# A change to a kernel

A Trainium2 kernel in raw Bass. Each change is traced through the code before it is run; then its result is given, and at the end why.

## The inputs

From the reference program:

~~~python
D_MODEL = 1024
BATCH = 1
SEQ = 256
DEPTH = 2
GRID_W = 64
CTX_LEN = 256
NORM_EPS = 1e-6
ROPE_THETA = 10000.0
Q_BLOCK = 128
GDN_HEADS = 8
GDN_DK = 64
GDN_DV = 64
GDN_CONV = 5
GDN_CHUNK = 64
GDN_QK_W = GDN_HEADS * GDN_DK
GDN_V_W = GDN_HEADS * GDN_DV
MLA_HEADS = 8
MLA_NOPE = 64
MLA_ROPE = 32
MLA_V = 64
MLA_Q_LORA = 256
MLA_KV_LORA = 128
NA_HEADS = 8
NA_DIM = 64
NA_WIN_H = 8
NA_WIN_W = 16
NA_W = NA_HEADS * NA_DIM
GQA_HEADS = 8
GQA_KV_HEADS = 2
GQA_DIM = 64
D_FF = -(-(8 * D_MODEL) // (3 * 256)) * 256
EVEN_SPLITS = (2 * GDN_QK_W + GDN_V_W, GDN_V_W, 2 * GDN_HEADS, 2 * GDN_HEADS, MLA_Q_LORA, MLA_KV_LORA, MLA_ROPE)
ODD_SPLITS = (NA_W, NA_W, NA_W, GQA_HEADS * GQA_DIM, GQA_KV_HEADS * GQA_DIM, GQA_KV_HEADS * GQA_DIM)
IN_EVEN = sum(EVEN_SPLITS)
IN_ODD = sum(ODD_SPLITS)
MIX_EVEN = GDN_V_W + MLA_HEADS * MLA_V
MIX_ODD = NA_W + GQA_HEADS * GQA_DIM
N_EVEN = (DEPTH + 1) // 2
N_ODD = DEPTH // 2
HEAD_DIM = 64
ATTN_WIDTH = D_MODEL // 2
KV_HEADS = 2
def setup_inputs(seed=0):
    out = dict(first_inputs(seed))
    for name, value in second_inputs(seed + 1).items():
        if name != "x":
            out[name + "_2"] = value
    return out
def setup_inputs(seed=0):
    import zlib
    import numpy as np
    out = dict(_drawn_inputs(seed))
    spreads = {}
    factors = {'mla_q_norm': 4.703,
     'mla_kv_norm': 2.98,
     'na_rpb': 12.351,
     'gqa_q_norm': 4.458,
     'gqa_k_norm': 4.477,
     'conv_ln_b_2': 4.665,
     'gdn_out_norm': 2.921}
    for name, (base, spread) in spreads.items():
        noise = np.random.default_rng([zlib.crc32(name.encode()), seed]).standard_normal(out[name].shape)
        drawn = base * np.exp(spread * noise) if base else spread * noise
        out[name] = jnp.asarray(drawn.astype(out[name].dtype))
    for name, factor in factors.items():
        out[name] = (out[name] * factor).astype(out[name].dtype)
    return out
~~~

## The kernel

This version passes the check below. Parts that the changes do not touch are left out, as marked.

~~~python
from contextlib import ExitStack
import concourse.bass as bass
from concourse import mybir
import numpy as np
F32 = mybir.dt.float32
I32 = mybir.dt.int32
ALU = mybir.AluOpType
ACT = mybir.ActivationFunctionType
AX = mybir.AxisListType.X
P = 128
D = 1024
KT = D // P
S = 256
T2 = 2 * S
GRID = 64
FF = 2816
FF2 = 4096
NEG = -1.0e30
TAKEN = -3.0e38
CHUNK = 64
HEADS = 8
TOPK = S // 4
CB = 16
RING = 5
EPS = 1e-6
LN_EPS = 1e-5
CONV = 31
def columns(width, start=0):
    return [list(range(start + P * i, start + P * (i + 1))) for i in range(width // P)]
EVEN_ODD = [0, 2, 4, 6, 1, 3, 5, 7]
def even_in_columns():
    ab = [[2048 + 8 * i + h for i in range(4) for h in EVEN_ODD] + [-1] * 32 + list(range(2464, 2496)) + [-1] * 32]
    return columns(2048) + ab + columns(256, 2080) + columns(128, 2336)
def paired(start):
    return [list(range(start + 64 * i, start + 64 * i + 64)) + list(range(start + 64 * (i + 4), start + 64 * (i + 4) + 64))
            for i in range(4)]
def pack_tiles(w, tiles, rows=None):
    rows = np.arange(w.shape[0]) if rows is None else rows
    out = []
    for t in tiles:
        t = np.array(t)
        b = np.zeros((len(rows), P), np.float32)
        b[:, t >= 0] = w[rows][:, t[t >= 0]]
        out.append(b.reshape(-1, P, P))
    return np.concatenate(out)
def pack_rows(w, tiles):
    b = pack_tiles(w, tiles)
    n = len(tiles)
    return np.ascontiguousarray(b.reshape(n, -1, P, P).transpose(1, 0, 2, 3)).reshape(-1, P, P)
def interleaved(a, b, k):
    return np.concatenate([a.reshape(-1, 1, k, P, P), b.reshape(-1, 1, k, P, P)], 1).reshape(-1, P, P)
def weight_blocks(x):
# ... lines 53 to 62 left out
    for i in range(2):
        if i == 1:
# ... lines 65 to 70 left out
            out.append(pack_rows(w, columns(128, 2176)))
            rows = np.concatenate([np.arange(512)] + [np.array(t) for t in paired(512)])
            out.append(pack_tiles(x["w_out_odd"][0], columns(D), rows))
        out.append(interleaved(pack_tiles(x["w_ffn_gate"][i], columns(FF)), pack_tiles(x["w_ffn_up"][i], columns(FF)), KT))
        out.append(pack_tiles(x["w_ffn_down"][i], columns(D)))
    for i in range(2):
# ... lines 77 to 90 left out
        out.append(np.stack([pool[:P, :P], pool[P:, P:]]))
        rows = np.concatenate([np.array(t) for t in paired(0)] + [np.arange(512, 1024)])
        out.append(pack_tiles(x["w_out_2"][i], columns(D), rows))
        out.append(pack_tiles(x["w_up_2"][i], columns(FF2)))
        out.append(pack_tiles(x["w_down_2"][i], columns(D)))
# ... lines 96 to 98 left out
def rotation(width, dims, start):
    r = np.zeros((P, P), np.float32)
    for b in range(0, P, width):
        for j in range(dims // 2):
            if b + start + dims <= P:
                r[b + start + dims // 2 + j, b + start + j] = -1.0
                r[b + start + j, b + start + dims // 2 + j] = 1.0
    return r
def axial(dims, theta=10000.0):
    t = np.arange(S)
    n = dims // 4
    inv = (np.float32(theta) ** (-np.arange(n, dtype=np.float32) / np.float32(n))).astype(np.float32)
    ang = np.concatenate([(t // GRID).astype(np.float32)[:, None] * inv, (t % GRID).astype(np.float32)[:, None] * inv], -1)
    return np.cos(ang).T.astype(np.float32), np.sin(ang).T.astype(np.float32)
# ... lines 113 to 156 left out
def layout(sizes):
    at, out = 0, {}
    for name, n in sizes.items():
        out[name] = (at, n)
        at += n
    return out, at
VECTOR_SIZES = {
# ... lines 164 to 169 left out
    def cols(a):
        return np.ascontiguousarray(np.moveaxis(a.reshape(a.shape[:-1] + (-1, P)), -1, 0)).reshape(P, -1)
    def twice(a):
        return np.concatenate([a.reshape(-1, 1)] * 2)
# ... lines 174 to 187 left out
    def __init__(self, sem):
        self.sem, self.n = sem, 0
    def reserve(self, k):
        b = self.n
        self.n += k
        return b
def need(eng, deps):
    for sig, count in deps:
        if count > 0:
            eng.wait_ge(sig.sem, count)
class Plan:
    ENGINES = ("sync", "gpsimd", "scalar", "vector", "tensor")
    def __init__(self, nc, ctx, const_at, vector_at, n_blocks):
# ... lines 201 to 204 left out
        self.free = 0
        self.const = self.sbuf("constants", sum(n for _, n in const_at.values()))
        self.vec = self.sbuf("vector_params", sum(n for _, n in vector_at.values()))
        self.ring = self.sbuf("weight_ring", RING * CB * P).rearrange("p (r n) -> p r n", r=RING)
        self.psum = ctx.enter_context(nc.psum_tensor("banks", [P, 8, 512], F32))
# ... lines 210 to 214 left out
    def sbuf(self, name, n, dt=F32):
        return self.ctx.enter_context(self.nc.sbuf_tensor(name, [P, n], dt))[:, :]
    def counter(self, name):
        if name not in self.counters:
            self.counters[name] = Counter(self.ctx.enter_context(self.nc.semaphore(name)))
        return self.counters[name]
    def c(self, name):
        at, n = self.const_at[name]
        return self.const[:, at:at + n]
    def v(self, name):
        at, n = self.vector_at[name]
        return self.vec[:, at:at + n]
    def bank(self, n, width=512):
        return self.psum[:, n, 0:width]
    def next_blocks(self, n, done):
        first = self.taken
        self.taken += n
        for c in range(first // CB, self.taken // CB + 1):
            self.last_use[c] = done
        return first
    def block(self, i, n=1):
        return self.ring[:, i // CB % RING, i % CB * P:(i % CB + n) * P]
    def arrived(self, pe, i):
        c = i // CB
        if c > self.seen_chunk:
            pe.wait_ge(self.chunk_arrived[c % RING].sem, 16 * (c // RING + 1))
            self.seen_chunk = c
    def add(self, **programs):
        self.programs.append(programs)
    def in_turn(self, eng, name):
        sig = self.steps[name]
        def step(ins):
            sig.n += 1
            ins.then_inc(sig.sem, 1)
            eng.wait_ge(sig.sem, sig.n)
            return ins
        return step
def matmul_stage(K, n_m, n_k, rhs, T, evac, deps, who=None, k_ready=None, rows=None, banks=(0, 1, 2, 3), squares=False):
    who = who or (lambda m: "scalar")
    made, out = K.counter("products"), {e: K.counter(f"taken_out_by_{e}") for e in ("scalar", "vector")}
    b = made.reserve(n_m)
    after = []
# ... lines 257 to 264 left out
    def sum_squares(dve):
        for m in range(1, n_m):
            dve.wait_ge(scalar_out.sem, after[m][1])
            if m > 1:
                dve.wait_ge(added.sem, sb + m - 1)
            dve.tensor_tensor(out=K.sums[:, 0:T], in0=K.sums[:, 0:T], in1=K.square[:, m % 2, 0:T], op=ALU.add).then_inc(added.sem, 1)
    def square(act, m, ps):
        if m >= 3:
            act.wait_ge(added.sem, sb + m - 2)
        return act.activation(K.square[:, m % 2, 0:T] if m else K.sums[:, 0:T], ps, ACT.Square)
    def tensor(pe):
        need(pe, deps)
        for m in range(n_m):
            if m >= nb:
                need(pe, [after[m - nb]])
            lo, hi = rows(m) if rows else (0, P)
            for k in range(n_k):
                if m == 0 and k_ready:
                    need(pe, k_ready(k))
                K.arrived(pe, first[m] + k)
                mm = pe.matmul(K.psum[lo:hi, banks[m % nb], 0:T], K.block(first[m] + k)[:, lo:hi], rhs(k), start=(k == 0), stop=(k == n_k - 1))
            mm.then_inc(made.sem, 1)
    def taker(mine):
        def program(eng):
            for m in range(n_m):
                if who(m) == mine:
                    lo, hi = rows(m) if rows else (0, P)
                    eng.wait_ge(made.sem, b + m + 1)
                    ins = evac(eng, m, K.psum[lo:hi, banks[m % nb], 0:T])
                    if squares:
                        ins = square(eng, m, K.psum[lo:hi, banks[m % nb], 0:T])
                    ins.then_inc(out[mine].sem, 1)
        return program
    K.add(tensor=tensor, scalar=taker("scalar"), vector=sum_squares if squares else taker("vector"))
# ... lines 299 to 304 left out
def token_stage(K, n_k, width, lhs, n_t, evac, deps, banks=(0, 1, 2, 3)):
# ... lines 306 to 309 left out
    def tensor(pe):
        need(pe, deps)
        for k in range(n_k):
            K.arrived(pe, first + k * n)
            for t in range(n_t):
                mm = pe.matmul(K.bank(banks[t], width), lhs(k, t), K.block(first + k * n, n)[:, 0:width], start=(k == 0), stop=(k == n_k - 1))
        mm.then_inc(made.sem, 1)
    def scalar(act):
        act.wait_ge(made.sem, b + 1)
        for t in range(n_t):
            evac(act, t, K.bank(banks[t], width)).then_inc(out.sem, 1)
    K.add(tensor=tensor, scalar=scalar)
    return [(out, e + n_t)]
def scale_stage(K, groups, T, lhs, scale, apply, deps, eps="eps", n_apply=None, src_ready=None, sums=None):
# ... lines 324 to 327 left out
    def scalar(act):
        need(act, deps)
        i = 0 if sums is None else 1
        for g, tiles in enumerate(groups):
            for t, src in enumerate(tiles if sums is None else []):
                if src_ready:
                    need(act, src_ready(t))
                if i >= K.n_square:
                    act.wait_ge(summed.sem, su + i - K.n_square + 1)
                act.activation(K.square[:, i % K.n_square, 0:T], src, ACT.Square).then_inc(squared.sem, 1)
                i += 1
            act.wait_ge(summed.sem, su + i)
# ... lines 340 to 355 left out
    def vector(dve):
        step = K.in_turn(dve, "vector")
        for g in range(len(groups)):
            dve.wait_ge(rooted.sem, ro + g + 1)
            r = K.inverse[:, g % 2, 0:T]
            step(dve.reciprocal(r, K.root[:, g % 2, 0:T]))
            apply(dve, g, r, lambda ins: ins.then_inc(applied.sem, 1))
    K.add(scalar=scalar, tensor=tensor, vector=vector)
    return applied, ap, [(applied, ap + (n_apply or len(groups)))]
def modulated_norm(K, h, T, lo, gain, shift, out, deps, src_ready=None):
    shifted = K.counter("shifted")
    b = shifted.reserve(KT)
    halves = range(lo // S, 2) if T == T2 or lo else range(2)
    def apply(dve, g, r, emit):
        for k in range(KT):
            for hf in halves:
                o = hf * S - lo
                ins = dve.scalar_tensor_tensor(out=out[:, k, o:o + S], in0=h[:, k, hf * S:hf * S + S], scalar=gain(k, hf), in1=r[:, o:o + S], op0=ALU.mult, op1=ALU.mult)
            emit(ins)
    applied, ap, ready = scale_stage(K, [[h[:, k, lo:lo + T] for k in range(KT)]], T, K.c("ones"), 1.0 / D, apply, deps, n_apply=KT, src_ready=src_ready)
    if shift is None:
        return (lambda k: [(applied, ap + k + 1)]), ready
    def scalar(act):
        for k in range(KT):
            act.wait_ge(applied.sem, ap + k + 1)
            for hf in halves:
                o = hf * S - lo
                ins = act.activation(out[:, k, o:o + S], out[:, k, o:o + S], ACT.Identity, bias=shift(k, hf))
            ins.then_inc(shifted.sem, 1)
    K.add(scalar=scalar)
    return (lambda k: [(shifted, b + k + 1)]), [(shifted, b + KT)]
def residual(K, h, T, lo, y, gain, deps):
    halves = range(lo // S, 2)
    def apply(dve, g, r, emit):
        marks = K.steps["vector"]
        for k in range(KT + 1):
            if k < KT:
                for hf in halves:
                    o = hf * S - lo
                    ins = dve.scalar_tensor_tensor(out=y[:, k, o:o + S], in0=y[:, k, o:o + S], scalar=gain(k, hf), in1=r[:, o:o + S], op0=ALU.mult, op1=ALU.mult)
                ins.then_inc(marks.sem, 1)
                marks.n += 1
            if k:
                dve.wait_ge(marks.sem, marks.n - (k < KT))
                emit(dve.tensor_tensor(out=h[:, k - 1, lo:lo + T], in0=h[:, k - 1, lo:lo + T], in1=y[:, k - 1, 0:T], op=ALU.add))
    applied, ap, ready = scale_stage(K, [[y[:, k, 0:T] for k in range(KT)]], T, K.c("ones"), 1.0 / D, apply, deps, n_apply=KT, sums=K.sums[:, 0:T])
    return ready, lambda k: [(applied, ap + k + 1)]
class Modulation:
    def __init__(self, K, layer, n, silu, mod, product_bank, turned_bank):
        self.K, self.layer, self.n, self.silu, self.mod = K, layer, n, silu, mod
        self.banks = product_bank, turned_bank
        self.sig = [K.counter(x) for x in ("mod_product", "mod_kept", "mod_turned", "mod_added")]
        self.at = [x.reserve(1) for x in self.sig]
        self.first = K.next_blocks(4 * KT, (self.sig[0], self.at[0] + 1))
        self.row = K.root[:, self.at[0] % 2, :]
    def after(self, i):
        return [(self.sig[i], self.at[i] + 1)]
    def product(self, pe):
        need(pe, self.K.silu_ready)
        for k in range(KT):
            self.K.arrived(pe, self.first + 4 * k)
            mm = pe.matmul(self.K.bank(self.banks[0]), self.silu[:, k, :], self.K.block(self.first + 4 * k, 4), start=(k == 0), stop=(k == KT - 1))
        mm.then_inc(self.sig[0].sem, 1)
    def keep(self, act):
        if self.at[2] >= 2:
            act.wait_ge(self.sig[2].sem, self.at[2] - 1)
        need(act, self.after(0))
        act.activation(self.row, self.K.bank(self.banks[0]), ACT.Copy).then_inc(self.sig[1].sem, 1)
    def turn(self, pe):
        need(pe, self.after(1))
        for j in range(4):
            mm = pe.transpose(self.K.bank(self.banks[1])[:, j * P:j * P + P], self.row[:, j * P:j * P + P], self.K.c("ident"))
        mm.then_inc(self.sig[2].sem, 1)
    def add(self, dve):
        need(dve, self.after(2))
        bias = self.K.v("b_mod").rearrange("p (l m) -> p l m", l=2)[:, self.layer, 4 * self.n:4 * self.n + 4]
        two = self.K.bank(self.banks[1]).rearrange("p (j c x) -> p j c x", j=4, c=2)[:, :, :, 0]
        dve.tensor_tensor(out=self.mod[:, self.layer, 4 * self.n:4 * self.n + 4, :], in0=two, in1=bc(bias, 2, 2), op=ALU.add).then_inc(self.sig[3].sem, 1)
def modulation_stage(K, chunks):
    def tensor(pe):
        for i, c in enumerate(chunks):
            if i >= 2:
                need(pe, chunks[i - 2].after(1))
            c.product(pe)
            if i:
                if i >= 3:
                    need(pe, chunks[i - 3].after(3))
                chunks[i - 1].turn(pe)
        need(pe, chunks[-3].after(3))
        chunks[-1].turn(pe)
    def scalar(act):
        for c in chunks:
            c.keep(act)
    def vector(dve):
        for c in chunks:
            c.add(dve)
    K.add(tensor=tensor, scalar=scalar, vector=vector)
    return chunks[-1].after(3)
def gain_stage(K, deps, todo):
    sig = K.counter("gains")
    b = sig.reserve(1)
    def vector(dve):
        need(dve, deps)
        todo(dve, K.in_turn(dve, "vector")).then_inc(sig.sem, 1)
    K.add(vector=vector)
    return [(sig, b + 1)]
def attention_stage(K, units, length, n_q, scale, q, k, values, bias, out, deps, buf, place="ident"):
    nk = length // P
    scored, maxed, probed, turned, turned_out, weighed, normed = (K.counter(n) for n in ("scores", "maxima", "probabilities", "turned", "turned_out", "weighed", "normalised"))
    n = units * n_q
    sc, mx, pr, tu, to = (s.reserve(n) for s in (scored, maxed, probed, turned, turned_out))
    we, no = weighed.reserve(units), normed.reserve(units)
    prob, probT, small, rec = buf
    def tensor(pe):
        need(pe, deps)
        def score(i):
            u, t = divmod(i, n_q)
            if i >= 2:
                pe.wait_ge(probed.sem, pr + i - 1)
            ps = K.bank(i % 2, length)
            b = bias(u, t) if bias else None
            mm = pe.matmul(ps, q(u, t), k(u), start=True, stop=b is None)
            if b is not None:
                w = b.shape[-1]
                mm = pe.matmul(ps[:, length - w:length], K.c(place), b, start=False, stop=True)
            mm.then_inc(scored.sem, 1)
        def turn(i):
            pe.wait_ge(probed.sem, pr + i + 1)
            if i >= 2:
                pe.wait_ge(turned_out.sem, to + i - 1)
            for kt in range(nk):
                mm = pe.transpose(K.bank(2 + i % 2)[:, kt * P:kt * P + P], prob[:, i % 2, kt * P:kt * P + P], K.c("ident"))
            mm.then_inc(turned.sem, 1)
        def weigh(u):
            pe.wait_ge(turned_out.sem, to + (u + 1) * n_q)
            if u >= 2:
                pe.wait_ge(normed.sem, no + u - 1)
            for kt in range(nk):
                mm = pe.matmul(K.bank(4 + u % 2, n_q * P), values(u, kt), probT[:, u % 2, kt, 0:n_q * P], start=(kt == 0), stop=(kt == nk - 1))
            mm.then_inc(weighed.sem, 1)
        for i in range(n + 3):
            if i < n:
                score(i)
            if 1 <= i <= n:
                turn(i - 1)
            if i >= 3 and (i - 3) % n_q == n_q - 1:
                weigh((i - 3) // n_q)
    def scalar(act):
        for i in range(n + 1):
            if i < n:
                act.wait_ge(maxed.sem, mx + i + 1)
                if i >= 2:
                    act.wait_ge(turned.sem, tu + i - 1)
                act.activation(prob[:, i % 2, 0:length], K.bank(i % 2, length), ACT.Exp, bias=small[:, 2 + i % 2:3 + i % 2], scale=scale).then_inc(probed.sem, 1)
            if i >= 1:
                j = i - 1
                u, t = divmod(j, n_q)
                act.wait_ge(turned.sem, tu + j + 1)
                if u >= 2 and t == 0:
                    act.wait_ge(weighed.sem, we + u - 1)
                act.activation(probT[:, u % 2, 0:nk, t * P:t * P + P], K.bank(2 + j % 2, length).rearrange("p (k n) -> p k n", k=nk), ACT.Copy).then_inc(turned_out.sem, 1)
    def vector(dve):
        step = K.in_turn(dve, "vector")
        def normalise(u):
            dve.wait_ge(weighed.sem, we + u + 1)
            p = 64 * (u % 2)
            ps = K.bank(4 + u % 2, n_q * P)
            step(dve.reciprocal(rec[p:p + 64, 0:n_q * P], ps[64 - p:128 - p, :]))
            dve.tensor_tensor(out=out(u), in0=ps[p:p + 64, :], in1=rec[p:p + 64, 0:n_q * P], op=ALU.mult).then_inc(normed.sem, 1)
# ... lines 525 to 533 left out
    K.add(tensor=tensor, scalar=scalar, vector=vector)
# ... lines 535 to 539 left out
    def tensor(pe):
        need(pe, deps)
        for i, (x, lo, hi, *_) in enumerate(items):
            if i >= 2:
                pe.wait_ge(done.sem, e + i - 1)
            pe.matmul(K.psum[lo:hi, 4 + i % 2, 0:T], rot[lo:hi, lo:hi], x, start=True, stop=True).then_inc(turned.sem, 1)
    def vector(dve):
        step = K.in_turn(dve, "vector")
        need(dve, deps)
        for i, (x, lo, hi, cos, sin, out) in enumerate(items):
            dve.wait_ge(turned.sem, b + i + 1)
            dve.tensor_tensor(out=tmp[lo:hi, 0, 0:T], in0=K.psum[lo:hi, 4 + i % 2, 0:T], in1=sin, op=ALU.mult)
            step(dve.tensor_tensor(out=tmp[lo:hi, 1, 0:T], in0=x, in1=cos, op=ALU.mult))
            ins = dve.tensor_tensor(out=out, in0=tmp[lo:hi, 0, 0:T], in1=tmp[lo:hi, 1, 0:T], op=ALU.add)
            ins.then_inc(done.sem, 1)
            if i < n - 1:
                dve.wait_ge(done.sem, e + i + 1)
    K.add(tensor=tensor, vector=vector)
    return [(done, e + n)]
def feed_forward(K, u, T, n_f, hidden, tmp, y, deps, k_ready, meanwhile=None):
# ... lines 560 to 564 left out
    def tensor(pe):
        need(pe, deps)
        for i in range(2 * n_f):
            if i >= 4:
                pe.wait_ge(mixed.sem, h + i // 2 - 1)
            for k in range(KT):
                if i == 0:
                    need(pe, k_ready(k))
                K.arrived(pe, first[i] + k)
                mm = pe.matmul(K.bank(i % 4, T), K.block(first[i] + k), u[:, k, 0:T], start=(k == 0), stop=(k == KT - 1))
            mm.then_inc(made.sem, 1)
    def scalar(act):
        for f in range(n_f):
            act.wait_ge(made.sem, b + 2 * f + 1)
            if f >= 2:
                act.wait_ge(mixed.sem, h + f - 1)
            act.activation(tmp[:, f % 2, 0:T], K.bank(2 * f % 4, T), ACT.Silu).then_inc(gated.sem, 1)
    def vector(dve):
        for f in range(n_f):
            dve.wait_ge(gated.sem, g + f + 1)
            dve.wait_ge(made.sem, b + 2 * f + 2)
            dve.tensor_tensor(out=hidden[:, f, 0:T], in0=K.bank((2 * f + 1) % 4, T), in1=tmp[:, f % 2, 0:T], op=ALU.mult).then_inc(mixed.sem, 1)
    K.add(tensor=tensor, scalar=scalar, vector=vector)
# ... lines 588 to 593 left out
    def __init__(self, *regions):
        self.regions = [[r, 0] for r in regions]
    def get(self, *shape):
        n = int(np.prod(shape))
        for r in self.regions:
            if r[1] + n <= r[0].shape[-1]:
                ap = r[0][:, r[1]:r[1] + n]
                r[1] += n
                if len(shape) == 1:
                    return ap
                names = "abcd"[:len(shape)]
                return ap.rearrange(f"p ({' '.join(names)}) -> p {' '.join(names)}", **{x: y for x, y in zip(names, shape)})
        raise ValueError(f"no room for {shape}: {[(r[0].shape, r[1]) for r in self.regions]}")
def bc(ap, axis, n):
    ap = ap.unsqueeze(axis)
    return ap.to_broadcast([n if i == axis else s for i, s in enumerate(ap.shape)])
def gate_stage(K, u, rows2, kpe, G, deps, k_ready):
    made, out, at_act, at_dve, done = (K.counter(n) for n in ("gate_products", "gate_out", "gate_scalar", "gate_vector", "gates_ready"))
# ... lines 612 to 664 left out
    K.add(tensor=tensor, vector=vector, scalar=scalar)
    return [(out, o + 1), (done, rd + 1), (at_act, sa + 5)]
def turn_stage(K, src, dst, deps):
    turned, out = K.counter("turned_tiles"), K.counter("turned_tiles_out")
    b, e = turned.reserve(4), out.reserve(4)
    def tensor(pe):
        need(pe, deps)
        for t in range(4):
            if t >= 2:
                pe.wait_ge(out.sem, e + t - 1)
            for m in range(4):
                mm = pe.transpose(K.bank(6 + t % 2)[:, m * P:m * P + P], src[:, m, t * P:t * P + P], K.c("ident"))
            mm.then_inc(turned.sem, 1)
    def scalar(act):
        for t in range(4):
            act.wait_ge(turned.sem, b + t + 1)
            act.activation(dst[:, t, :], K.bank(6 + t % 2), ACT.Copy).then_inc(out.sem, 1)
    K.add(tensor=tensor, scalar=scalar)
    return [(out, e + 4)]
def delta_unit(K, B, G, d, t, fill, adds, deps):
# ... lines 685 to 688 left out
    A, E, C, X, Y = B["mats"]
# ... lines 690 to 701 left out
    def hit(eng, name, k=1):
        eng.wait_ge(sg[name].sem, at[name] + k)
    def hs(m, h):
        return m[:, 4 * (h % 2) + h // 2, :]
# ... lines 706 to 806 left out
    def vector(dve):
# ... lines 808 to 810 left out
        def coef(m):
            return bc(m.rearrange("p (q i) -> p q i", q=2), 3, 64)
# ... lines 813 to 818 left out
        hit(dve, "d_rowsum")
        rows = two(0)
        for n in range(8):
            ins = dve.tensor_scalar(E[:, n, :], rows[:, n, :], G["gc"][:, d, t, n:n + 1], 0.0, ALU.subtract, ALU.min)
        ins.then_inc(sg["d_diff"].sem, 1)
        if fill[0]:
# ... lines 825 to 835 left out
        def mask(lv, gr):
            g = slice(4 * gr, 4 * gr + 4)
            dve.tensor_tensor(out=E[:, g, :], in0=C[:, g, :], in1=bc(level[:, 6 * d + lv, :], 1, 4), op=ALU.mult).then_inc(sg["d_mask"].sem, 1)
# ... lines 839 to 877 left out
    K.add(tensor=tensor, scalar=scalar, vector=vector)
    return [(sg["d_o_out"], at["d_o_out"] + 1), (sg["d_uw_out"], at["d_uw_out"] + 1)]
def even_mixer(K, R, u, deps, k_ready, mod_pieces):
    T = T2
# ... lines 882 to 887 left out
    G = R.gate
# ... lines 889 to 895 left out
    def tensor(pe):
        need(pe, deps)
        for m in range(16):
            if m >= 4:
                pe.wait_ge(padded.sem, pb + min(m - 3, 12))
            for k in range(KT):
                if m == 0:
                    need(pe, k_ready(k))
                K.arrived(pe, first[m] + k)
                mm = pe.matmul(K.bank(m % 4), K.block(first[m] + k), u[:, k, :], start=(k == 0), stop=(k == KT - 1))
            mm.then_inc(made.sem, 1)
    def gpsimd(pool):
        for x in pads:
            ins = pool.memset(x, 0.0)
        ins.then_inc(clear.sem, 1)
# ... lines 911 to 937 left out
    K.add(tensor=tensor, scalar=scalar, vector=vector, gpsimd=gpsimd)
    ready_qkv, ready_gate = [(silued, si + 12)], [(go, gb + 4)]
    ready_g = gate_stage(K, u, R.rows, kpe, G, ready_gate, lambda k: [])
    lora = matmul_stage(K, 3, KT, lambda k: u[:, k, :], T,
                        lambda e, m, ps: e.activation((qd[:, m, :] if m < 2 else kvd[:, 0, :]), ps, ACT.Copy), ready_g)
    def unit(dve, g, r, emit):
        x = qkvT[:, g, :]
        if g < 4:
            emit(dve.scalar_tensor_tensor(out=x, in0=x, scalar=CHUNK ** -0.5, in1=r, op0=ALU.mult, op1=ALU.mult))
        else:
            emit(dve.tensor_tensor(out=x, in0=x, in1=r, op=ALU.mult))
    _, _, unit_ready = scale_stage(K, [[qkvT[:, g, :]] for g in range(8)], T, K.c("halves"), 1.0, unit, ready_qkv + lora)
    ga = Area(R.u, R.y, R.arena[:, 10240:], R.m[:, 2048:])
    B = {"mats": [ga.get(8, P) for _ in range(5)], "ktok": ga.get(4, 512), "vtok": ga.get(4, 512)}
# ... lines 952 to 964 left out
    def clear_states(pool):
        need(pool, r2)
        for d in range(2):
            ins = pool.memset(B["states"][d][0], 0.0)
        ins.then_inc(zero.sem, 1)
    K.add(gpsimd=clear_states)
# ... lines 971 to 979 left out
    O = B["O"]
    def gated(dve, g, r, emit):
        step = K.in_turn(dve, "vector")
        step(dve.scalar_tensor_tensor(out=O[:, g, :], in0=O[:, g, :], scalar=K.v("gdn_out_norm"), in1=r, op0=ALU.mult, op1=ALU.mult))
        emit(dve.tensor_tensor(out=O[:, g, :], in0=O[:, g, :], in1=gate[:, g, :], op=ALU.mult))
    _, _, gdn_ready = scale_stage(K, [[O[:, g, :]] for g in range(4)], T, K.c("halves"), 1.0 / 64, gated, ready)
    def normed(x, gain):
        def apply(dve, g, r, emit):
            for k, ap in enumerate(x):
                ins = dve.scalar_tensor_tensor(out=ap, in0=ap, scalar=gain[:, k:k + 1], in1=r, op0=ALU.mult, op1=ALU.mult)
            emit(ins)
        return apply
# ... lines 992 to 1001 left out
    K.add(gpsimd=lambda pool: (need(pool, rk), pool.memset(values, 1.0).then_inc(filled.sem, 1)))
    mq = matmul_stage(K, HEADS, 2, lambda kk: qd[:, kk, :], T, lambda e, m, ps: e.activation(q[0:96, m, :], ps, ACT.Copy), rk + rq, rows=lambda m: (0, 96))
    def nope(e, m, ps):
        e.activation(k[0:64, 2 * m, :], ps[0:64, :], ACT.Copy)
        return e.activation(k[0:64, 2 * m + 1, :], ps[64:128, :], ACT.Copy)
    mk = matmul_stage(K, 4, 1, lambda kk: kvd[:, 0, :], T, nope, mq)
    def value(e, t, ps):
        v = ps.rearrange("p (i q n) -> p i q n", i=4, q=2)
        o = values[:, t].rearrange("p (i q) n -> p i q n", q=2)
        e.activation(o[:, :, 0, 0:64], v[:, :, 0, :], ACT.Copy)
        return e.activation(o[:, :, 1, 64:128], v[:, :, 1, :], ACT.Copy)
# ... lines 1013 to 1019 left out
    K.add(vector=lambda dve: (need(dve, rr), dve.tensor_copy(k[64:96], bc(kpe[64:96, :], 1, 8)).then_inc(spread.sem, 1)))
# ... lines 1021 to 1027 left out
def attention_buffers(K, area):
    return area.get(2, 512), area.get(2, 4, 2 * P), K.small, area.get(2 * P)
# ... lines 1030 to 1038 left out
    def fill(pool):
        need(pool, deps)
        pool.memset(nv, 1.0)
        pool.memset(gv, 1.0).then_inc(filled.sem, 1)
    K.add(gpsimd=fill)
# ... lines 1044 to 1047 left out
    def value(e, t, ps):
        v = ps.rearrange("p (i q n) -> p i q n", i=4, q=2)
        o = nv[:, t].rearrange("p (i q) n -> p i q n", q=2)
        e.activation(o[:, :, 0, 0:64], v[:, :, 0, :], ACT.Copy)
        return e.activation(o[:, :, 1, 64:128], v[:, :, 1, :], ACT.Copy)
    def group_value(e, t, ps):
        e.activation(gv[:, t, 0, 0:64], ps[:, 0:64], ACT.Copy)
        return e.activation(gv[:, t, 1, 64:128], ps[:, 64:128], ACT.Copy)
# ... lines 1056 to 1058 left out
    def head_norm(x, gain):
        def apply(dve, g, rs, emit):
            emit(dve.scalar_tensor_tensor(out=x(g), in0=x(g), scalar=K.v(gain), in1=rs, op0=ALU.mult, op1=ALU.mult))
        return apply
# ... lines 1063 to 1075 left out
def bias_load(K, R, rpb, deps):
    loaded = K.counter("bias_loaded")
    lb = loaded.reserve(16 * 4 * HEADS)
    def gpsimd(pool):
        need(pool, deps)
        for r in range(4):
            for h in range(HEADS):
                src = bass.AP(rpb.tensor, rpb.offset + (h * 15 + 7 - r) * 31 + 15 - 63, [[1, 64], [31, 4], [1, 64]])
                pool.dma_start(R.table[64 * (r % 2):64 * (r % 2) + 64, h, r // 2, :].rearrange("p (a b) -> p a b", a=4), src).then_inc(loaded.sem, 16)
    K.add(gpsimd=gpsimd)
    return [(loaded, lb + 16 * 4 * HEADS)]
def bias_window(K, R, deps):
    done = K.counter("bias_ready")
    db = done.reserve(1)
    def vector(dve):
        need(dve, deps)
        step = K.in_turn(dve, "vector")
        flat = R.table.rearrange("p h t (r c) -> p (h t r) c", c=64)
        step(dve.scalar_tensor_tensor(out=flat, in0=flat, scalar=8.0, in1=bc(K.c("window"), 1, 64), op0=ALU.mult, op1=ALU.mult))
        dve.tensor_tensor(out=flat, in0=flat, in1=bc(K.c("outside"), 1, 64), op=ALU.add).then_inc(done.sem, 1)
    K.add(vector=vector)
    return [(done, db + 1)]
def position_tables(K, R, deps):
# ... lines 1099 to 1105 left out
    def vector(dve):
        need(dve, deps)
        step = K.in_turn(dve, "vector")
        step(dve.tensor_copy(ang, R.positions))
        step(dve.tensor_scalar(ang, ang, K.c("dsa_freq"), None, ALU.mult))
        step(dve.tensor_scalar(turns, ang, 1.0 / two_pi, 12582912.0, ALU.mult, ALU.add))
        step(dve.tensor_scalar(turns, turns, 12582912.0, None, ALU.subtract))
        for part in (c1, c2, c3):
            step(dve.scalar_tensor_tensor(out=ang, in0=turns, scalar=-part, in1=ang, op0=ALU.mult, op1=ALU.add))
        dve.tensor_scalar(ang, ang, 3.1415925, -3.1415925, ALU.min, ALU.max).then_inc(a.sem, 1)
    def scalar(act):
        act.wait_ge(a.sem, ab + 1)
        K.in_turn(act, "scalar")(act.activation(quarter, ang, ACT.Abs))
        act.activation(R.dsa_sin, ang, ACT.Sin)
        act.activation(R.dsa_cos, quarter, ACT.Sin, bias=K.c("half_pi"), scale=-1.0).then_inc(b.sem, 1)
    K.add(vector=vector, scalar=scalar)
    return [(b, sb + 1)]
def sparse_mixer(K, R, layer, u, deps, k_ready):
# ... lines 1124 to 1139 left out
    def clear(pool):
        need(pool, deps)
        pool.memset(cpad[:, :, 0:CONV - 1], 0.0)
        pool.memset(ppad[:, :, 0:16], 0.0)
        for x in sums:
            pool.memset(x[:, :, 0:16], 0.0)
        pool.memset(values, 1.0).then_inc(cleared.sem, 1)
    K.add(gpsimd=clear)
    def take(e, m, ps):
        if m < 2:
            return e.activation(ga[:, m, :], ps, ACT.Copy)
        if m < 4:
            return e.activation(gs[:, m - 2, :], ps, ACT.Sigmoid)
        if m < 6:
            return e.activation(ppad[:, m - 4, 16:], ps, ACT.Copy)
        m -= 6
        o = q[:, m, :] if m < 4 else kk[:, 0, :] if m < 5 else qi[:, m - 5, :] if m < 13 else ki[:, 0, :]
        return e.activation(o, ps, ACT.Copy)
# ... lines 1158 to 1163 left out
    def col(name, m, n=2):
        return K.v(name)[:, layer * n + m:layer * n + m + 1]
    def convolve(dve):
# ... lines 1167 to 1185 left out
        for n, s in enumerate(sums):
            rows, m = slice(64 * (n % 2), 64 * (n % 2) + 64), n // 2
            ins = dve.tensor_tensor(out=z[rows, m, :], in0=s[rows, m, 16:], in1=count[rows, m, :], op=ALU.mult)
        step(ins)
        dve.tensor_tensor(out=z, in0=z, in1=ppad[:, :, 16:], op=ALU.subtract).then_inc(conv.sem, 1)
    K.add(vector=convolve)
    mean, centred = K.counter("channel_means"), K.counter("centred")
    mb, xb = mean.reserve(1), centred.reserve(1)
    def mean_product(pe):
        pe.wait_ge(conv.sem, cd + 1)
        for m in range(2):
            mm = pe.matmul(K.bank(6, S), K.c("ones"), acc[:, m, :], start=(m == 0), stop=(m == 1))
        mm.then_inc(mean.sem, 1)
    def centre(dve):
        dve.wait_ge(mean.sem, mb + 1)
        for m in range(2):
            ins = dve.scalar_tensor_tensor(out=xc[:, m, :], in0=K.bank(6, S), scalar=-1.0 / 256, in1=acc[:, m, :], op0=ALU.mult, op1=ALU.add)
        ins.then_inc(centred.sem, 1)
    K.add(tensor=mean_product, vector=centre)
    tokens = lambda k, t: u[:, k, t * P:t * P + P]
    def value(e, t, ps):
        e.activation(values[:, t, 0, 0:64], ps[:, 0:64], ACT.Copy)
        return e.activation(values[:, t, 1, 64:128], ps[:, 64:128], ACT.Copy)
    r = token_stage(K, KT, P, tokens, 2, value, r)
    r = token_stage(K, KT, 16, tokens, 2, lambda e, t, ps: e.activation(wi[:, t, :], ps, ACT.Copy, scale=1.0 / 32), r)
    def scaled(dve, g, rs, emit):
        for m in range(2):
            ins = dve.tensor_tensor(out=xc[:, m, :], in0=xc[:, m, :], in1=rs, op=ALU.mult)
        emit(ins)
# ... lines 1215 to 1217 left out
    def activate(act, after=rc):
        need(act, after)
        for m in range(2):
            ins = act.activation(xc[:, m, :], xc[:, m, :], ACT.Silu, bias=col("conv_ln_b", m), scale=col("conv_ln_g", m))
        ins.then_inc(act_done.sem, 1)
    K.add(scalar=activate)
# ... lines 1224 to 1227 left out
    db, rb, ab, kb = dots.reserve(32), relued.reserve(32), added.reserve(32), masked.reserve(1)
    causal = K.c("causal").rearrange("p (t n) -> p t n", t=2)
    def dot_products(pe):
        need(pe, rr)
        for i in range(32):
            t, h = divmod(i, 16)
            p = 64 * (h % 2)
            if i >= 2:
                pe.wait_ge(relued.sem, rb + i - 1)
            pe.matmul(K.bank(i % 2, S), qi[p:p + 64, h // 2, t * P:t * P + P], ki[p:p + 64, 0, :], start=True, stop=True).then_inc(dots.sem, 1)
    def relus(act):
        for i in range(32):
            act.wait_ge(dots.sem, db + i + 1)
            if i >= 2:
                act.wait_ge(added.sem, ab + i - 1)
            act.activation(relu[:, i % 2, :], K.bank(i % 2, S), ACT.Relu).then_inc(relued.sem, 1)
    def select(dve):
        need(dve, rr)
        step = K.in_turn(dve, "vector")
        for t in range(2):
            for h in range(16):
                i = 16 * t + h
                dve.wait_ge(relued.sem, rb + i + 1)
                if h:
                    dve.wait_ge(added.sem, ab + i)
                    ins = dve.scalar_tensor_tensor(out=work, in0=relu[:, i % 2, :], scalar=wi[:, t, h:h + 1], in1=work, op0=ALU.mult, op1=ALU.add)
                else:
                    ins = dve.tensor_scalar(work, relu[:, i % 2, :], wi[:, t, h:h + 1], None, ALU.mult)
                ins.then_inc(added.sem, 1)
            dve.wait_ge(added.sem, ab + 16 * t + 16)
            step(dve.tensor_tensor(out=work, in0=work, in1=causal[:, t, :], op=ALU.add))
            for _ in range(TOPK // 8):
                step(dve.max(top, work))
                step(dve.match_replace(work, top, work, TAKEN))
            step(dve.tensor_scalar(mask[:, t, :], work, TAKEN / 2, NEG, ALU.is_gt, ALU.mult))
            step(dve.tensor_tensor(out=mask[:, t, :], in0=mask[:, t, :], in1=causal[:, t, :], op=ALU.add)) if t == 0 else \
                dve.tensor_tensor(out=mask[:, t, :], in0=mask[:, t, :], in1=causal[:, t, :], op=ALU.add).then_inc(masked.sem, 1)
    K.add(tensor=dot_products, scalar=relus, vector=select)
    rc = matmul_stage(K, 2, 2, lambda k: xc[:, k, :], S, lambda e, m, ps: e.activation(mix[:, 4 + m, :], ps, ACT.Copy), [(act_done, ad + 1), (relued, rb + 32)] + rc)
    for g in range(2):
        rc = matmul_stage(K, 1, 1, lambda k, g=g: z[:, g, :], S, lambda e, m, ps, g=g: e.activation(mix[:, 6 + g, :], ps, ACT.Copy, scale=col("pool_scale", g)), rc + [(conv, cd + 2)])
    ra = attention_stage(K, HEADS, S, 2, 64 ** -0.5,
                         lambda h, t: q[64 * (h % 2):64 * (h % 2) + 64, h // 2, t * P:t * P + P],
                         lambda h: kk[64 * (h % 2):64 * (h % 2) + 64, 0, :], lambda h, kt: values[:, kt, h % 2, :],
                         lambda h, t: mask[:, t, :], lambda h: mix[64 * (h % 2):64 * (h % 2) + 64, h // 2, :], [(masked, kb + 1)] + rr + rc, buf)
    return ra + rc
class Regions:
    pass
def program(nc, weights, const, vectors, x, p_in, rows, rpb, positions, out, const_at, vector_at, n_blocks):
    with ExitStack() as ctx:
        K = Plan(nc, ctx, const_at, vector_at, n_blocks)
        R = Regions()
        h = K.sbuf("residual", KT * T2).rearrange("p (k n) -> p k n", k=KT)
        R.u, R.y, R.m = K.sbuf("normed", KT * T2), K.sbuf("branch", KT * T2), K.sbuf("mix", KT * T2)
        u, y, R.mix = (a.rearrange("p (k n) -> p k n", k=KT) for a in (R.u, R.y, R.m))
        R.arena = K.sbuf("arena", 10820 + 4096)
        K.n_square = 2
        K.square = K.sbuf("squares", 2 * T2).rearrange("p (i n) -> p i n", i=2)
        K.root = K.sbuf("roots", 2 * T2).rearrange("p (i n) -> p i n", i=2)
        K.sums = K.root[:, 1]
        K.inverse = K.sbuf("inverses", 2 * T2).rearrange("p (i n) -> p i n", i=2)
        K.small = K.sbuf("attention_small", 4)
        mod = K.sbuf("modulation", 2 * 48 * 2).rearrange("p (l m c) -> p l m c", l=2, m=48)
        gains = K.sbuf("gains", 2 * 4 * 16).rearrange("p (l s k c) -> p l s k c", l=2, s=4, k=KT)
        silu = K.sbuf("silu_cond", KT * P).rearrange("p (k n) -> p k n", k=KT)
        R.rows = K.sbuf("decay_rows", 32)
        R.positions = K.sbuf("position_row", S, I32)
        gate = K.sbuf("gates", 64 * 11 + 16 + 128 + 64)
        ga = Area(gate)
        R.gate = {n: ga.get(4, 16) for n in ("x", "mag", "ex", "lg", "g", "beta")}
        R.gate["ea"] = ga.get(16)
        R.gate |= {n: ga.get(2, 4, 8) for n in ("gc", "egc", "ekd", "diff")}
        R.gate |= {"gl_raw": ga.get(2, 4, 16), "gl": ga.get(2, 8, 4)}
        loaded = K.counter("inputs_loaded")
        silued = K.counter("condition")
        lb = loaded.reserve(16 * 6)
        def load(act):
            for dst, src in ((K.const, const), (K.vec, vectors), (h.rearrange("p k n -> p (k n)"), x), (R.rows, rows.to_broadcast([P, 32])), (R.positions, positions.to_broadcast([P, S]))):
                act.dma_start(dst, src).then_inc(loaded.sem, 16)
        have = [(loaded, 16 * 5)]
        sb = silued.reserve(1)
        def condition(act):
            need(act, have)
            cond = K.v("cond").rearrange("p (k c) -> p k c", k=KT)
            for c in range(2):
                ins = act.activation(silu[:, :, 64 * c:64 * c + 64], bc(cond[:, :, c], 2, 64), ACT.Silu)
            ins.then_inc(silued.sem, 1)
        K.add(scalar=load)
        K.add(scalar=condition)
        K.silu_ready = [(silued, sb + 1)]
        def gain_products(layer, slots):
            def todo(dve, step):
                for s in slots:
                    name, part = (("g_pre_mix", 1), ("g_post_mix", 2), ("g_pre_ffn", 4), ("g_post_ffn", 5))[s]
                    m = mod[:, layer, 8 * part:8 * part + 8, :]
                    g = bc(K.v(name)[:, 8 * layer:8 * layer + 8], 2, 2)
                    if s % 2 == 0:
                        step(dve.tensor_scalar(gains[:, layer, s], m, 1.0, None, ALU.add))
                        ins = dve.tensor_tensor(out=gains[:, layer, s], in0=gains[:, layer, s], in1=g, op=ALU.mult)
                    else:
                        ins = dve.tensor_tensor(out=gains[:, layer, s], in0=m, in1=g, op=ALU.mult)
                return ins
            return todo
        def gain(layer, s):
            return lambda k, hf: gains[:, layer, s, k, hf:hf + 1]
        def shift(layer, part):
            return lambda k, hf: mod[:, layer, 8 * part + k, hf:hf + 1]
        r = modulation_stage(K, [Modulation(K, 0, n, silu, mod, 4 + n % 2, 6 + n % 2) for n in range(4)])
        r = gain_stage(K, r + have, gain_products(0, (0,)))
        kr, r = modulated_norm(K, h, T2, 0, gain(0, 0), shift(0, 0), u, r)
        pieces = [lambda a, b, i=i, n=n: Modulation(K, i, n, silu, mod, a, b) for i, n in [(0, n) for n in range(4, 12)] + [(1, n) for n in range(12)]]
        r = even_mixer(K, R, u, r[:0], kr, pieces)
        rest = gain_stage(K, r, gain_products(0, (1, 2, 3)))
        rest = gain_stage(K, rest, gain_products(1, (0, 1, 2, 3)))
        r = r + rest
        r = matmul_stage(K, KT, KT, lambda k: R.mix[:, k, :], T2, lambda e, m, ps: e.activation(y[:, m, :], ps, ACT.Copy), r, squares=True)
        r, tiles = residual(K, h, T2, 0, y, gain(0, 1), r)
        table_ready = []
        for layer in range(2):
            T, lo = (T2, 0) if layer == 0 else (S, S)
            if layer == 1:
                kr, _ = modulated_norm(K, h, T2, 0, gain(1, 0), shift(1, 0), u, [], tiles)
                full = R.arena
                R.arena = full[:, 0:10820]
                R.mixed = full[:, 10820:10820 + KT * S].rearrange("p (k n) -> p k n", k=KT)
                r = odd_mixer(K, R, u, r, kr, table_ready)
                R.arena = full
                r = matmul_stage(K, KT, KT, lambda k: R.mixed[:, k, :], S, lambda e, m, ps: e.activation(y[:, m, 0:S], ps, ACT.Copy), r, squares=True)
                r, tiles = residual(K, h, S, S, y, gain(1, 1), r)
            kr, _ = modulated_norm(K, h, T, lo, gain(layer, 2), shift(layer, 3), u, [], tiles)
            fa = Area(R.arena)
            hidden, tmp = fa.get(22, T), fa.get(2, T)
            if layer == 0:
                R.table = R.m.rearrange("p (h t n) -> p h t n", h=HEADS, t=2)
                table_loaded = bias_load(K, R, rpb, r)
            else:
                R.angle, R.turns, R.quarter, R.dsa_sin, R.dsa_cos = (R.m[:, 2048 + S * i:2048 + S * i + S] for i in range(5))
                R.positions_ready = position_tables(K, R, r)
            r = feed_forward(K, u, T, FF // P, hidden, tmp, y, [], kr, (lambda: table_ready.extend(bias_window(K, R, table_loaded))) if layer == 0 else None)
            r, tiles = residual(K, h, T, lo, y, gain(layer, 3), r)
        lat = h[:, :, S:T2]
        pT = R.u[:, KT * S:KT * S + 4 * S].rearrange("p (l k n) -> p l k n", l=2, k=2)
        p_ready = K.counter("ple_loaded")
        pb = p_ready.reserve(16)
        r0 = r
        def load_p(act):
            need(act, r0)
            act.dma_start(pT, p_in).then_inc(p_ready.sem, 16)
        K.add(scalar=load_p)
        u2 = R.u[:, 0:KT * S].rearrange("p (k n) -> p k n", k=KT)
        y2 = R.y[:, 0:KT * S].rearrange("p (k n) -> p k n", k=KT)
        R.mix2 = R.m[:, 0:KT * S].rearrange("p (k n) -> p k n", k=KT)
        for layer in range(2):
            def plain(name, layer=layer):
                return lambda k, hf: K.v(name)[:, 8 * layer + k:8 * layer + k + 1]
            kr, _ = modulated_norm(K, h, S, S, plain("norm_mix_pre"), None, u2, [], tiles)
            r = sparse_mixer(K, R, layer, u2, r, kr)
            r = matmul_stage(K, KT, KT, lambda k: R.mix2[:, k, :], S, lambda e, m, ps: e.activation(y2[:, m, :], ps, ACT.Copy), r, squares=True)
            r, tiles = residual(K, h, S, S, y2, plain("norm_mix_post"), r)
            kr, _ = modulated_norm(K, h, S, S, plain("norm_mlp_pre"), None, u2, [], tiles)
            hidden = R.arena[:, 0:FF2 // P * S].rearrange("p (k n) -> p k n", n=S)
            sqd = K.counter("hidden_squared")
            made = K.counter("taken_out_by_scalar")
            base = made.n
            r = matmul_stage(K, FF2 // P, KT, lambda k: u2[:, k, :], S, lambda e, m, ps: e.activation(hidden[:, m, :], ps, ACT.Relu), [], k_ready=kr)
            qb = sqd.reserve(FF2 // P)
            def squares(dve, base=base, hidden=hidden):
                for m in range(FF2 // P):
                    dve.wait_ge(made.sem, base + m + 1)
                    dve.tensor_tensor(out=hidden[:, m, :], in0=hidden[:, m, :], in1=hidden[:, m, :], op=ALU.mult).then_inc(sqd.sem, 1)
# ... lines 1398 to 1402 left out
            def embed(dve, m, ps):
                K.in_turn(dve, "vector")(dve.tensor_tensor(out=y2[:, m, :], in0=y2[:, m, :], in1=ps, op=ALU.mult))
                return dve.tensor_tensor(out=lat[:, m, :], in0=lat[:, m, :], in1=y2[:, m, :], op=ALU.add)
# ... lines 1406 to 1410 left out
        def store(sp):
            need(sp, final)
            sp.dma_start(out, lat).then_inc(stored.sem, 16)
            sp.wait_ge(stored.sem, 16)
# ... lines 1415 to 1417 left out
        def _(sp):
            for c in range(K.n_chunks):
                if c >= RING:
                    need(sp, [K.last_use[c - RING]])
                sp.dma_start(K.ring[:, c % RING, :], weights[c]).then_inc(K.chunk_arrived[c % RING].sem, 16)
            store(sp)
        @block.gpsimd
        def _(pool):
            for s in K.programs:
                if "gpsimd" in s:
                    s["gpsimd"](pool)
        @block.scalar
        def _(act):
            for s in K.programs:
                if "scalar" in s:
                    s["scalar"](act)
        @block.vector
        def _(dve):
            for s in K.programs:
                if "vector" in s:
                    s["vector"](dve)
        @block.tensor
        def _(pe):
            for s in K.programs:
                if "tensor" in s:
                    s["tensor"](pe)
def kernel(**inputs):
# ... lines 1445 to 1453 left out
    const_at, n_const = layout({k: v.shape[1] for k, v in parts.items()})
    const = np.concatenate(list(parts.values()), 1)
    vector_at, n_vec = layout(VECTOR_SIZES)
    vp = vector_parts(x)
    vectors = np.concatenate([vp[k] for k in VECTOR_SIZES], 1)
    tokens = np.concatenate([x["ctx"][0], x["x"][0]])
    xT = np.ascontiguousarray(tokens.T.reshape(KT, P, T2).transpose(1, 0, 2)).reshape(P, KT * T2)
    pT = np.ascontiguousarray(x["p_2"][:, 0].reshape(2, S, 2, P).transpose(3, 0, 2, 1))
    rows = np.concatenate([x["gdn_a_log"][0][:, EVEN_ODD].reshape(1, 16), x["gdn_dt_bias"][0][:, EVEN_ODD].reshape(1, 16)], 1)
    arrays = {"weights": weights, "const": const, "vectors": vectors, "tokens": xT, "ple": pT, "rows": np.ascontiguousarray(rows),
              "rpb": np.ascontiguousarray(x["na_rpb"][0]), "positions": np.ascontiguousarray(x["positions_2"])}
    nc = bacc.Bacc("TRN2", target_bir_lowering=False, num_devices=1)
    args = [nc.dram_tensor("in_" + k, a.shape, mybir.dt.from_np(a.dtype), kind="ExternalInput").ap() for k, a in arrays.items()]
    out = nc.dram_tensor("out", (P, KT, S), F32, kind="ExternalOutput").ap()
# ... lines 1468 to 1472 left out
~~~

## The check

Each version is built for the chip and then run in the instruction-level simulator with its race detector on. The run must end, and the outputs must be finite and agree with the reference within bounds. A version can fail by a data race, a semaphore race, a deadlock, NaN or inf, wrong values, a read of memory that it has not written, or a refusal by the build. The simulator fills memory that was never written with NaN and refuses most reads of bytes that still belong to an earlier tile.

## Change 1, to the kernel above

~~~diff
--- before.py
+++ after.py
@@ -1300,14 +1300,16 @@
         R.gate |= {"gl_raw": ga.get(2, 4, 16), "gl": ga.get(2, 8, 4)}
         loaded = K.counter("inputs_loaded")
         silued = K.counter("condition")
-        lb = loaded.reserve(16 * 6)
+        vectors_loaded = K.counter("vectors_loaded")
         def load(act):
-            for dst, src in ((K.const, const), (K.vec, vectors), (h.rearrange("p k n -> p (k n)"), x), (R.rows, rows.to_broadcast([P, 32])), (R.positions, positions.to_broadcast([P, S]))):
+            act.dma_start(K.vec, vectors).then_inc(vectors_loaded.sem, 16)
+            for dst, src in ((K.const, const), (h.rearrange("p k n -> p (k n)"), x), (R.rows, rows.to_broadcast([P, 32])), (R.positions, positions.to_broadcast([P, S]))):
                 act.dma_start(dst, src).then_inc(loaded.sem, 16)
-        have = [(loaded, 16 * 5)]
+        have_vectors = [(vectors_loaded, 16)]
+        have = [(loaded, 16 * 4)] + have_vectors
         sb = silued.reserve(1)
         def condition(act):
-            need(act, have)
+            need(act, have_vectors)
             cond = K.v("cond").rearrange("p (k c) -> p k c", k=KT)
             for c in range(2):
                 ins = act.activation(silu[:, :, 64 * c:64 * c + 64], bc(cond[:, :, c], 2, 64), ACT.Silu)
~~~

### Trace

1. The diff, in order.
 - `lb = loaded.reserve(16 * 6)` goes; a counter `vectors_loaded` is created.
 - `load` issues `K.vec` first, with +16 on `vectors_loaded`. Const, residual `h`, `R.rows` and `R.positions` follow with +16 each on `loaded`.
 - `have` becomes `loaded` >= 64 plus `vectors_loaded` >= 16. `have_vectors` is `vectors_loaded` >= 16.
 - `condition` on the scalar engine waits for `have_vectors` only. It reads `K.v("cond")` and writes `silu`, with +1 on `condition`.

2. Is the new count right? `loaded` has four transfers, 4 * 16 = 64, and the wait is for 64, the full total. A partial mix of completions cannot reach 64 early. `vectors_loaded` has one transfer and a wait for 16, the full increment, which the Trainium skill (DMA: Bandwidth & Descriptors) gives as the value that means all data landed. No printed wait on `loaded` keeps 80, so none is starved. `lb` has no printed reader in `program`; the removed reservation only moved a Python count. The counts close.

3. Does `condition` itself read anything outside `K.vec`? It builds `cond` from `K.v("cond")`, which is `self.vec`, and writes `silu` in two calls, c = 0 and 1, columns 0 to 63 and 64 to 127. The increment sits on the second. Its only loaded input is covered by `vectors_loaded` >= 16, so this place is sound.

4. What went with the removed wait? Formerly `condition` >= 1 implied all five loads had landed, for everyone who waited on it. Now it implies only the vectors. The consumers are those of `K.silu_ready`, which is `[(silued, sb + 1)]`, with sb = 0. `Modulation.product` waits for it on the tensor engine, then reads `silu` and ring blocks. The ring has its own waits in `K.arrived`. The product reads no constant.

5. The following stage is `modulation_stage` with n = 0..3. Tensor program:
 - i = 0: `c.product` into bank 4, `mod_product` = 1.
 - i = 1: product into bank 5, then `chunks[0].turn(pe)`.
 - i = 2: waits `chunks[0].after(1)`, product, `turn` of 1.
 - i = 3: waits `chunks[1].after(1)`, product, `chunks[0].after(3)`, `turn` of 2; finally waits `chunks[1].after(3)` and turns 3.
 `turn` does `need(pe, self.after(1))`, i.e. `mod_kept` >= 1, then four times `pe.transpose(..., self.row[...], self.K.c("ident"))`. `K.c` is `self.const[:, at:at + n]`, the destination of the const DMA.

6. Does anything order the const DMA before that read? The chain behind `mod_kept` = 1 is `keep(0)` on the scalar engine, which waits `mod_product` >= 1 (`self.at[2]` is 0, so no other wait). `mod_product` comes from `product`, which follows `condition` >= 1 and weight chunk arrivals. `condition` follows `vectors_loaded` >= 16. No link contains `loaded`. The scalar engine issued the const DMA before `condition`, but issuing is not landing: the same skill page says nothing orders DMAs across the 16 engines and completion is not FIFO per issuing engine. The weight chunks come from the sync queue on `chunk_arrived`, unrelated to `loaded`. So const's write and the tensor read of `ident` are unordered. Turns 1, 2 and 3 share this: `chunks[0].after(3)` leads to `add` on the vector engine, which waits only `mod_turned`.

7. Could `add` or later readers be exposed too? `add` reads `K.v("b_mod")`, covered through the `condition` chain. `gain_stage(K, r + have, ...)` waits for both counters on the vector engine, and `gains` >= 1 comes after. `modulated_norm` takes that as deps, and its scalar program does `need(act, deps)` before squaring `h`, so `h` is ordered after 64. Lines in `scale_stage` and `gate_stage` are partly left out; the reads of `rows` and `positions` follow later in program order on engines that pass this point. These close on what is printed; the fault lies only before `gains`.

8. How would it show? An access by the tensor engine to const bytes that an in-flight DMA writes, with no wait joining them, is a race on every schedule. On a chip, should the const transfer be late, the transpose would read stale bytes, but that depends on timing: the first product also awaits weight chunks, so const will probably have landed.

9. Weighing: the counters and the vector reads are sound. The first certain fault is the unordered pair, const DMA write against `ident` read in `turn` of chunk 0. The forecast is that the race detector reports a data race on the constants.

Verdict before the run: it fails with a data race (chance of passing: 4 in 100).

### Result

The version failed with a data race.

~~~text
RaceCondition: Single-core race (core 0)
READ(constants) without proper synchronization with prior op WRITE(constants) that updates inputs_loaded to 16, but this READ only waited on inputs_loaded >= 0. The prior op is SDMA packets on HWDGE queue of Activation (qActDynamicHW) engines 0,1,2,3,4,5,6,7,8,9,10,11,12,13,14,15 (#1 on engine 0).
Prior Instruction I-610 : ACT DMACopy out=[dt.float32@constants_set:[[5124, 128], [1, 5124]]] in=[dt.float32@in_const_set:[[5124, 128], [1, 5124]]] queue=qActDynamicHW mode=Copy oob_is_err=True cce_op=AluOpType.bypass single_packet=False ant_dge_precooked=True  update:S[inputs_loaded]+=16
Current Instruction I-6431 :  PE Matmult wait:S[mod_kept]>=1 out=[dt.float32@banks_set+3072:[[4096, 128], [1, 128]]] in=[dt.float32@constants_set+128:[[5124, 128], [1, 128]], dt.float32@roots_set:[[1024, 128], [1, 128]]] start_tensor_calc=True stop_tensor_calc=True is_transpose=True tile_size=(128, 128) tile_position=(0, 0) 
~~~

## Trying a fix

Step 6 found it: the READ(constants) in I-6431 is the `K.c("ident")` transpose in `turn`, waiting only for `mod_kept` >= 1, while I-610 brings `inputs_loaded` to 16. The tensor engine needs the full `loaded` count before its first `turn`; `condition` can keep its shorter wait.

~~~diff
--- before.py
+++ after.py
@@ -432,5 +432,5 @@
         two = self.K.bank(self.banks[1]).rearrange("p (j c x) -> p j c x", j=4, c=2)[:, :, :, 0]
         dve.tensor_tensor(out=self.mod[:, self.layer, 4 * self.n:4 * self.n + 4, :], in0=two, in1=bc(bias, 2, 2), op=ALU.add).then_inc(self.sig[3].sem, 1)
-def modulation_stage(K, chunks):
+def modulation_stage(K, chunks, turn_deps=()):
     def tensor(pe):
         for i, c in enumerate(chunks):
@@ -439,4 +439,6 @@
             c.product(pe)
             if i:
+                if i == 1:
+                    need(pe, turn_deps)
                 if i >= 3:
                     need(pe, chunks[i - 3].after(3))
@@ -1335,5 +1337,5 @@
         def shift(layer, part):
             return lambda k, hf: mod[:, layer, 8 * part + k, hf:hf + 1]
-        r = modulation_stage(K, [Modulation(K, 0, n, silu, mod, 4 + n % 2, 6 + n % 2) for n in range(4)])
+        r = modulation_stage(K, [Modulation(K, 0, n, silu, mod, 4 + n % 2, 6 + n % 2) for n in range(4)], have)
         r = gain_stage(K, r + have, gain_products(0, (0,)))
         kr, r = modulated_norm(K, h, T2, 0, gain(0, 0), shift(0, 0), u, r)
~~~

The tensor engine waits for `loaded` >= 64 and `vectors_loaded` >= 16 before the first transpose, and its later constant reads follow in program order. `gain_stage` already joins `have` for the vector and scalar engines. Both counts are full totals, and the loads wait for nothing, so no deadlock arises. The residual risk is a reader in left-out lines, perhaps on gpsimd, that relied on the old `condition` wait; that seems unlikely. Chance of passing: 93 in 100.

The patched version passed the check.

The run confirms that waiting for `have` before the first `turn` orders the `ident` read after its load; the patched version was not run on a chip. The patch cures the fault and keeps the early `condition`. It gives up any transpose before all five loads, since the constants share `loaded` with three other transfers. The reader in left-out lines that the forecast allowed for did not show. The printed code shows no other place to mend.

## Why change 1 failed

The Trainium skill (DMA: Bandwidth & Descriptors) makes the full semaphore increment the ordering available; issue order is not landing order. That rule decides the case.

Before the change `condition` did `need(act, have)` with 80 on `loaded`, so the tensor engine's waits downstream of it carried the landing of the constants too.

A chip could be harmed, since a late transfer would feed the transpose stale bytes of `ident`; how often was not measured.

The trace in hindsight. The verdict before the run was right, and step 6 decided it. Recounted, four transfers give 64, four chunks make `chunks[-3]` equal `chunks[1]`, and chunk 0 turns in bank 6, as the message's output offset 3072 = 6 * 512 shows. Step 7 rested partly on left-out lines of `scale_stage` and `gate_stage` when it limited the fault to reads before `gains`; the pass of the patched version does not test that limit, since the tensor engine's new wait also covers its reads after `gains`. Step 8's "const will probably have landed" is a guess, not run; the message settles only that the read is unordered. No second fault showed.

To carry over. When a wait on one semaphore for several DMAs is narrowed to the one buffer its stage reads, follow the later reads on the stage's own engine and the semaphores derived from that stage to other engines, and check that every operand read there that one of those DMAs loads, constants such as `ident` included, still has its DMA's full count behind it.
